# A change to a kernel

A Trainium2 kernel in raw Bass for eight cores. Each change is traced through the code before it is run; then its result is given, and at the end why.

## The inputs

From the reference program:

~~~python
D_MODEL = 1024
BATCH = 1
SEQ = 512
DEPTH = 2
DEC_BATCH = 1
DEC_SEQ = 64
PAST_LEN = 512
CHUNK = 64
N_A_LAYERS = DEPTH // 2
N_B_LAYERS = DEPTH - N_A_LAYERS
MLSTM_HEADS = 8
MLSTM_QK_DIM = D_MODEL // (2 * MLSTM_HEADS)
MLSTM_V_DIM = D_MODEL // MLSTM_HEADS
MLSTM_IN_WIDTH = 2 * MLSTM_HEADS * MLSTM_QK_DIM + MLSTM_HEADS * MLSTM_V_DIM + D_MODEL + 2 * MLSTM_HEADS
GATE_SOFTCAP = 15.0
SB_HEADS = 8
SB_HEAD_DIM = D_MODEL // SB_HEADS
SB_QUERY_BLOCK = 128
D_FF = 2816
CONV_WIDTH = 3
NORM_EPS = 1e-6
NEG_BIG = -1e30
kernel_name = "yoco_mlstm_stickbreaking_convffn_step"
_drawn_inputs = setup_inputs
def setup_inputs(seed: int = 0) -> dict:
    key = jax.random.key(seed)
    ks = jax.random.split(key, 24)
    f32 = jnp.float32
    D = D_MODEL
    def nrm(k, shape, scale):
        return jax.random.normal(k, shape, f32) * scale
    b_gates = jnp.concatenate([nrm(ks[10], (N_A_LAYERS, MLSTM_HEADS), 0.1),
                               3.0 + nrm(ks[11], (N_A_LAYERS, MLSTM_HEADS), 0.1)], axis=-1)
    return {
        'x_prompt': nrm(ks[0], (BATCH, SEQ, D), 1.0),
        'x_sample': nrm(ks[1], (DEC_BATCH, DEC_SEQ, D), 1.0),
        'cache_k': nrm(ks[2], (DEC_BATCH, PAST_LEN, SB_HEADS, SB_HEAD_DIM), 1.0),
        'cache_v': nrm(ks[3], (DEC_BATCH, PAST_LEN, SB_HEADS, SB_HEAD_DIM), 1.0),
        'state_mlstm_c': nrm(ks[4], (N_A_LAYERS, DEC_BATCH, MLSTM_HEADS, MLSTM_QK_DIM, MLSTM_V_DIM), 0.1),
        'state_mlstm_n': nrm(ks[5], (N_A_LAYERS, DEC_BATCH, MLSTM_HEADS, MLSTM_QK_DIM), 0.1),
        'state_mlstm_m': nrm(ks[6], (N_A_LAYERS, DEC_BATCH, MLSTM_HEADS), 0.5),
        'state_ffn_conv': nrm(ks[7], (DEPTH, DEC_BATCH, CONV_WIDTH - 1, D_FF), 1.0),
        'g_mix_norm': 1.0 + nrm(ks[8], (DEPTH, D), 0.02),
        'w_mlstm_in': nrm(ks[9], (N_A_LAYERS, D, MLSTM_IN_WIDTH), D ** -0.5),
        'b_mlstm_gates': b_gates,
        'g_mlstm_out': 1.0 + nrm(ks[12], (N_A_LAYERS, D), 0.02),
        'w_mlstm_out': nrm(ks[13], (N_A_LAYERS, D, D), D ** -0.5),
        'g_kv_norm': 1.0 + nrm(ks[14], (D,), 0.02),
        'w_kv': nrm(ks[15], (D, 2 * D), D ** -0.5),
        'w_sb_q': nrm(ks[16], (N_B_LAYERS, D, D), D ** -0.5),
        'w_sb_o': nrm(ks[17], (N_B_LAYERS, D, D), D ** -0.5),
        'g_ffn_norm': 1.0 + nrm(ks[18], (DEPTH, D), 0.02),
        'w_ffn_up': nrm(ks[19], (DEPTH, D, 2 * D_FF), D ** -0.5),
        'w_ffn_conv': nrm(ks[20], (DEPTH, CONV_WIDTH, D_FF), CONV_WIDTH ** -0.5),
        'b_ffn_conv': nrm(ks[21], (DEPTH, D_FF), 0.02),
        'w_ffn_down': nrm(ks[22], (DEPTH, D_FF, D), D_FF ** -0.5),
        'g_final': 1.0 + nrm(ks[23], (D,), 0.02),
    }
def setup_inputs(seed=0):
    import zlib
    import numpy as np
    out = dict(_drawn_inputs(seed))
    spreads = {}
    factors = {'state_mlstm_n': 64.0,
     'state_mlstm_m': 3.321,
     'g_mlstm_out': 4.769,
     'g_kv_norm': 8.239,
     'b_ffn_conv': 4.036,
     'g_final': 24.25,
     'cache_k': 10.779,
     'g_ffn_norm': 2.749}
    for name, (base, spread) in spreads.items():
        noise = np.random.default_rng([zlib.crc32(name.encode()), seed]).standard_normal(out[name].shape)
        drawn = base * np.exp(spread * noise) if base else spread * noise
        out[name] = __import__('jax').numpy.asarray(drawn.astype(out[name].dtype))
    for name, factor in factors.items():
        out[name] = (out[name] * factor).astype(out[name].dtype)
    return out
~~~

## The kernel

This version passes the check below. Parts that the changes do not touch are left out, as marked.

~~~python
import numpy as np
import concourse.bass as bass
import concourse.mybir as mybir
from contextlib import ExitStack
P = 128
D, KT = 1024, 8
NT, OLD = 512, 384
W = 128
TS, PAST = 64, 512
HEAD = 62
OWN = 65
SHARE = W - TS
H, PAIRS, DK, DV, DH = 8, 4, 64, 128, 128
DA = DV + 1
FF, FT = 2816, 22
EPS, CAP, NEG_BIG, REACH = 1e-6, 15.0, -1e30, 104.0
GEM_MAX = 16.0
G_LI, G_LF, G_ROWS = 0, 32, 40
R_RESUME, R_PADDED, R_RESTART, R_STATE, R_OTHER, ROWS = 0, 1, 2, 3, 4, 5
CORES = 8
GROUPS, GH = 2, 4
GN = GH * W
WINDOWS = (0, 126, 252, 378)
EARLIER = len(WINDOWS)
LAST = OLD
EXT = OLD + NT
RUNS = (("A", LAST), ("B", 0)) + tuple(("A", w) for w in WINDOWS) + (("A", LAST), ("B", 1))
FAST_RUNS = 2
C_MIXA, C_OUT, C_FFNA, C_KV, C_MIXB, C_FFNB = 0, 8, 16, 24, 32, 40
C_CONV = 48
C_PREV = C_CONV + 2 * 4 * FT
C_ALL = C_PREV + 2 * 2 * FT
OFF_K, OFF_V, OFF_Q, OFF_O, OFF_OUT = 0, 4, 12, 16, 24
OFF_FFN = 32
FG, LAG = FT // 2, 2
LATE = FG - 2
def ffn_blocks():
    seq = []
    for g in range(FG + LAG):
        if g < FG:
            seq += [("up", g, j) for j in range(4)]
        if g >= LAG:
            seq += [("down", 2 * (g - LAG)), ("down", 2 * (g - LAG) + 1)]
    return seq
FFN_BLOCKS = ffn_blocks()
def ffn_block_splits(what):
    return what[0] == "up" or what[1] % 2 == 0
def splits_ahead_of(g):
    return 4 * min(g, FG) + max(0, min(g - LAG, FG))
FFN_SPLITS = splits_ahead_of(FG + LAG)
OFF_KA = OFF_FFN + len(FFN_BLOCKS)
# ... lines 52 to 58 stand in the diff
WARM = 14
SPLIT_AT = (1, 3, 5)
NUM_HEADS = ((0, 1, 2), (3, 4, 5), (6, 7))
ACT = mybir.ActivationFunctionType
ALU = mybir.AluOpType
AX = mybir.AxisListType
F32, F32R, I32 = mybir.dt.float32, mybir.dt.float32r, mybir.dt.int32
LN_EXP = "natural_log_exp_and_others"
def paired(r):
    return r + 1 < len(RUNS) and RUNS[r + 1][0] == "B"
def blocks_of(r):
    if RUNS[r][0] == "B":
        return NB
    return OFF_VA if paired(r) else OFF_VA + H
MASK_CACHE, MASK_LAST, MASKS = EARLIER, EARLIER + 1, EARLIER + 2
def key_tiles(general):
    last = [MASK_CACHE, MASK_LAST]
    return list(range(EARLIER)) + last if general else last
def first_query(tile):
    return W - TS if tile == MASK_CACHE else 0
def plan():
    block, first, use, where, turns, release, fill = 0, {}, {}, [], [0] * BANKS, [], {}
    inside, nxt, held = 0, 0, ()
    for r, (kind, ws) in enumerate(RUNS):
        first[r] = block
        def new(*name, full=True):
            nonlocal nxt
            while nxt % BANKS in held:
                nxt += 1
            bank = nxt % BANKS
            assert (r,) + name not in use
            use[(r,) + name] = len(where)
            where.append((bank, turns[bank]))
            turns[bank] += 1
            nxt += 1
            if full:
# ... lines 95 to 110 left out
        def ffn(k):
# ... lines 112 to 114 left out
            for g in range(FG):
# ... lines 116 to 120 left out
                elif g <= LAG:
# ... lines 122 to 195 left out
        assert block - first[r] == blocks_of(r)
    first[len(RUNS)] = block
    return first, use, where, release, fill
FIRST, USE, WHERE, RELEASE, FILL = plan()
def splits(kind, o):
    if kind == "A" and OFF_K <= o < OFF_Q:
        return True
    at = o - (OFF_FFN if kind == "A" else OFF_FFNB)
    return 0 <= at < len(FFN_BLOCKS) and ffn_block_splits(FFN_BLOCKS[at])
# ... lines 205 to 211 left out
SPLIT = split_order()
SPLIT_BLOCKS = list(SPLIT)
# ... lines 214 to 230 left out
class Steps:
    def __init__(self, eng, sem):
        self.eng, self.sem, self.n = eng, sem, 0
    def link(self, ins):
        self.wait(self.mark(ins))
    def mark(self, ins):
        ins.then_inc(self.sem, 1)
        self.n += 1
        return self.n
    def wait(self, count):
        self.eng.wait_ge(self.sem, count)
def build(nc, A, O):
    ctx = ExitStack()
    with ctx:
        def sb(name, shape, dt=F32, scope=ctx):
            return scope.enter_context(nc.sbuf_tensor(name, shape, dt))
        def sem(name):
            return ctx.enter_context(nc.semaphore(name))
        wraw = sb("wraw", [P, NRAW, D])
        whi, wlo = sb("whi", [P, NSP, D], F32R), sb("wlo", [P, NSP, D], F32R)
# ... lines 251 to 301 left out
        early.close()
        kf = sb("kf", [P, PAIRS, W], scope=load)
        sb("rest2", [P, (KT + NSQ0) * NT - 8 * NT - OLD - 3 * W], scope=load)
        gates = ExitStack()
        rows, nb = sb("rows", [H, ROWS, NT], scope=gates), sb("nb", [H, NT], scope=gates)
        gates.close()
        dec, wb = sb("dec", [P, H, W], scope=gates), sb("wb", [P, H, W], scope=gates)
        kwo = sb("kwo", [P, 3, H * DK], scope=gates)
        gates.close()
        load.close()
        stream.close()
        mix.close()
        late = ExitStack()
        xq = sb("xq", [P, KT, W], scope=late)
        kT, vv = sb("kT", [P, H, W], scope=late), sb("vv", [P, D], scope=late)
        kc, vc = sb("kc", [P, H, W], scope=late), sb("vc", [P, D], scope=late)
        att = ExitStack()
        qb = sb("qb", [P, H, W], scope=att)
        KTS = len(key_tiles(True))
        zc, za = sb("zc", [P, KTS, GN], scope=att), sb("za", [P, KTS, GN], scope=att)
        sp = za
        ah = sb("ah", [P, H, W], scope=att)
        kg, vg = sb("kg", [P, EARLIER, H, W], scope=att), sb("vg", [P, EARLIER, D], scope=att)
        att.close()
        tail = ExitStack()
        xf = sb("xf", [P, KT, 2, W], F32R, tail)
        tok, ytok = sb("tok", [P, 2, 512], scope=tail), sb("ytok", [P, D], scope=tail)
        acc, gel = sb("acc", [P, 2, 2, W], scope=tail), sb("gel", [P, 2, 2, W], scope=tail)
        hid, hb = sb("hid", [P, 3, 2, W], scope=tail), sb("hb", [P, 3, 2, W], F32R, tail)
        xy, y2 = sb("xy", [P, D], scope=tail), sb("y2", [P, D], scope=tail)
        ysq = sb("ysq", [P, 2, 512], scope=tail)
        gfin = sb("gfin", [P, D], scope=tail)
        yst = sb("yst", [P, 8], scope=tail)
        tail.close()
        late.close()
        banks = ctx.enter_context(nc.psum_tensor("banks", [P, BANKS, 512], F32))
# ... lines 338 to 344 stand in the diff
        dve_done, act_done, pool_done = sem("dve_done"), sem("act_done"), sem("pool_done")
        consts_ready, psum_clear, warm_ready = sem("consts_ready"), sem("psum_clear"), sem("warm_ready")
        gain_loaded, half_loaded, half_high, w_halves = sem("gain_loaded"), sem("half_loaded"), sem("half_high"), sem("w_halves")
        par_loaded, win_loaded, gates_loaded = sem("par_loaded"), sem("win_loaded"), sem("gates_loaded")
        x_loaded = [sem(f"x_loaded{m}") for m in range(KT)]
        sq0_ready, sq0_used = sem("sq0_ready"), sem("sq0_used")
        gate_stored, dec_loaded, wb_loaded, dec_masked = sem("gate_stored"), sem("dec_loaded"), sem("wb_loaded"), sem("dec_masked")
        sq_ready, sq_used, rstd_raw = sem("sq_ready"), sem("sq_used"), sem("rstd_raw")
        x_high, x_split, rstd_ready = sem("x_high"), sem("x_split"), sem("rstd_ready")
        xw_ready, xn_ready = sem("xw_ready"), sem("xn_ready")
        xf_high, xf_ready, prev_ready = sem("xf_high"), sem("xf_ready"), sem("prev_ready")
        g_high, g_split = sem("g_high"), sem("g_split")
        gate_act, gate_dve = sem("gate_act"), sem("gate_dve")
        rows_loaded, ones_ready = sem("rows_loaded"), sem("ones_ready")
        kw_ready, dec_shift, dec_ready, qw_ready = sem("kw_ready"), sem("dec_shift"), sem("dec_ready"), sem("qw_ready")
        den_ready, hsq_ready, hvar_ready, inv_ready = sem("den_ready"), sem("hsq_ready"), sem("hvar_ready"), sem("inv_ready")
        tanh_ready, hx_ready = sem("tanh_ready"), sem("hx_ready")
        conv_ready, gelu_ready, hid_ready = sem("conv_ready"), sem("gelu_ready"), sem("hid_ready")
        f_high, f_split, rows_taken = sem("f_high"), sem("f_split"), sem("rows_taken")
        cache_loaded, cache_added = sem("cache_loaded"), sem("cache_added")
        spilled, spill_loaded = sem("spilled"), sem("spill_loaded")
        zc_ready, zc_log, sp_ready = sem("zc_ready"), sem("zc_log"), sem("sp_ready")
        prob_ready = sem("prob_ready")
        flag_ready, y_stat, y_raw, y_ready = sem("flag_ready"), sem("y_stat"), sem("y_raw"), sem("y_ready")
        y_squared = sem("y_squared")
        y_stored, k_stored, tail_stored = sem("y_stored"), sem("k_stored"), sem("tail_stored")
        gbias_scaled, small_loaded, masks_loaded = sem("gbias_scaled"), sem("small_loaded"), sem("masks_loaded")
        q_cleared, gfin_loaded = sem("q_cleared"), sem("gfin_loaded")
        def fb(ap):
            return ap.bitcast(F32)
        def bank(u):
            return banks[:, WHERE[u][0], :]
        def full(eng, u):
            eng.wait_ge(out_full, FILL[u])
        def freed(ins, u):
# ... lines 380 to 385 stand in the diff
                eng.wait_ge(out_full, FILL[n])
            else:
                eng.wait_ge(w_used, n)
        def by_heads(ap, h=GH):
# ... lines 390 to 423 stand in the diff
                run(r)
            eng.wait_ge(flag_ready, 1)
            short = eng.value_load(flag[0:1, 0:1])
            with eng.If(short == 1):
                for r in range(FAST_RUNS, len(RUNS)):
                    run(r)
# ... lines 430 to 443 stand in the diff
                    n = A_NO[r]
                    if r == FAST_RUNS:
                        dma.wait_ge(y_stored, 32)
                        dma.wait_ge(k_stored, 2 * 16)
                        dma.wait_ge(tail_stored, 3 * 16)
                    if n > 1:
                        dma.wait_ge(spilled, 32 * (n - 1))
                    def x_tile(m):
                        dma.dma_start(xraw[:, m, :], A["x"][m, :, ws:ws + NT]).then_inc(x_loaded[m], 16)
# ... lines 453 to 468 stand in the diff
                    load_blocks(r, OFF_V, OFF_Q)
                    dma.dma_start(x[:, :, :], A["x"][:, :, ws + OLD:ws + NT].rearrange("k p t -> p k t")
                                  ).then_inc(win_loaded, 16)
                    load_blocks(r, OFF_Q, blocks_of(r))
                else:
                    load_blocks(r, 0, NB)
                    dma.wait_ge(y_ready, 2 * B_NO[r] + 1)
                    dma.dma_start(O["y"][:, 0:512], y2[:, 0:512]).then_inc(y_stored, 16)
                    dma.wait_ge(y_stored, 32 * (B_NO[r] + 1))
            both_paths(dma, run)
        @block.tensor
        def _(pe):
            mm = nc.tensor.matmul
            tr = nc.tensor.transpose
            def take(u):
                at, turn = WHERE[u]
                if turn:
                    pe.wait_ge(out_free[at], turn)
                return bank(u)
            def ready(b):
# ... lines 489 to 495 stand in the diff
            def stats(r, k, first, end, column=False):
                s = NORMS.squares[r, k]
                out = bank(USE[r, "ms", k]) if first else take(USE[r, "ms", k])
                for m in range(first, end):
                    pe.wait_ge(sq_ready, KT * s + m + 1)
                    if column:
                        ins = mm(out[:, 0:1], sq[:, m % NSQ, :], mean_d[:, 0:1], start=(m == 0), stop=(m == KT - 1))
                    else:
                        ins = mm(out[:, 0:W], mean_d[:, :], sq[:, m % NSQ, :], start=(m == 0), stop=(m == KT - 1))
                    ins.then_inc(out_full if m == KT - 1 else sq_used, 1)
            def lagging_stats(r, k, m):
                if m >= STAT_LAG:
                    stats(r, k, m - STAT_LAG, m - STAT_LAG + 1, True)
            def last_stats(r, k):
                stats(r, k, KT - STAT_LAG, KT, True)
            def roots_by_tokens(u, stat, tiles):
                out = take(u)
                pe.wait_ge(rstd_ready, stat + 1)
                for t in range(tiles):
                    ins = tr(out[:, t * H:(t + 1) * H], rstd[0:H, t * P:(t + 1) * P], ident[0:H, 0:H])
                ins.then_inc(out_full, 1)
            def window_block(b, out, src, n, first=True, last=True, k0=0, wait=None):
                ready(b)
                for k in range(n):
                    if wait is not None:
                        wait(k0 + k)
                    ins = mm(out, wraw[:, b % NRAW, k * P:(k + 1) * P], src[:, k0 + k, :],
                             start=(first and k == 0), stop=(last and k == n - 1))
                return ins
            def whole_block(b, u, src, wait=None):
                window_block(b, take(u)[:, 0:W], src, KT, wait=wait).then_inc(out_full, 1)
            def four_blocks(b, u, src, wait=None, behind_first=None):
                out = take(u)
                for j in range(4):
                    ins = window_block(b + j, out[:, j * W:(j + 1) * W], src, KT, wait=wait if j == 0 else None)
# ... lines 531 to 533 left out
            def values(r, b, parts=(0, 1)):
                for c in parts:
                    out = take(USE[r, "va", c])
                    for g in range(4):
                        at = b + 4 * c + g
                        ready(at)
                        for kk in range(2):
                            k = 2 * g + kk
                            ins = mm(out, xn[:, k, :], wraw[:, at % NRAW, kk * 512:(kk + 1) * 512], start=(k == 0),
                                     stop=(k == KT - 1))
                        ins.then_inc(out_full if g == 3 else w_used, 1)
            def ffn(r, b0, k, y, begin=None):
                base = g_base(r)
                def up(g, j, out):
                    b = b0 + FFN_BLOCKS.index(("up", g, j))
# ... lines 549 to 564 left out
                def down(f, c):
                    b, g = b0 + FFN_BLOCKS.index(("down", f)), f // 2
# ... lines 567 to 570 left out
                    if f % 2:
                        return mm(y[c], hid[:, g % 3, 1, :], wraw[:, b % NRAW, cols], start=False, stop=(f == FT - 1))
# ... lines 573 to 576 left out
                for g in range(FG):
                    out = take(USE[r, "U", g])
                    for j in range(4):
                        up(g, j, out)
# ... lines 581 to 584 left out
                        elif j == 0 and g <= LAG:
                            transposed(g - 1)
                    if g >= LAG:
                        for f in (2 * (g - LAG), 2 * (g - LAG) + 1):
                            down(f, 0)
                            down(f, 1).then_inc(w_used, 1)
                            if f % 2 == 0:
                                transposed(g)
                for f in range(2 * LATE, FT):
                    ins = down(f, 0)
                ins.then_inc(out_full, 1)
                for f in range(2 * LATE, FT):
                    down(f, 1).then_inc(out_full if f == FT - 1 else w_used, 1)
# ... lines 598 to 605 left out
            def run_a(r, ws):
                b0, n = FIRST[r], A_NO[r]
                def token_block(b, outs, g, done, wait=None, behind=None):
                    if b:
                        ready(b)
                    for kk in range(2):
                        k = 2 * g + kk
                        if b == 0:
                            pe.wait_ge(w_halves, kk + 1)
# ... lines 615 to 650 left out
                def gate_columns():
                    out = take(USE[r, "cols"])
                    pe.wait_ge(gate_act, GATE_EXPS * (n + 1))
                    for j, src in enumerate((gold[:, 0:P], gold[:, P:2 * P], gold[:, 2 * P:3 * P], ga[:, OLD:NT], gem[:, :],
                                             gwin[:, :])):
                        ins = tr(out[:, j * H:(j + 1) * H], src, ident[0:H, 0:H])
                    ins.then_inc(out_full, 1)
                between = {(0, 2, 0): own_keys, (0, 3, 0): gate_columns}
                for c in range(2):
                    outs = [take(USE[r, "v", c, t]) for t in range(4)]
                    for g in range(4):
                        token_block(b0 + OFF_V + c * 4 + g, outs, g, g == 3,
                                    behind=lambda kk: between.get((c, g, kk), lambda: None)())
                pe.wait_ge(xw_ready, n + 1)
                four_blocks(b0 + OFF_Q, USE[r, "q"], xn)
# ... lines 666 to 684 left out
                four_blocks(b0 + OFF_O, USE[r, "o", 0], xn)
# ... lines 686 to 697 left out
                four_blocks(b0 + OFF_O + 4, USE[r, "o", 1], xn)
# ... lines 699 to 711 left out
                for m in range(KT):
                    whole_block(b0 + OFF_OUT + m, USE[r, "out", m], hx,
# ... lines 714 to 716 left out
                ffn(r, b0 + OFF_FFN, 1, y)
                out = take(USE[r, "ka", 0])
                for half in range(2):
                    for j in range(4):
                        b = b0 + OFF_KA + j
                        if not half:
                            ready(b)
                        for k in range(4 * half, 4 * half + 4):
                            if j == 0:
                                pe.wait_ge(xn_ready, KT * NORMS.norm[r, 2] + k + 1)
                            ins = mm(out[:, j * W:(j + 1) * W], wraw[:, b % NRAW, k * P:(k + 1) * P], xn[:, k, :],
# ... lines 728 to 730 left out
                        elif j == 0:
                            y_turned(r, 1)
                stats(r, 2, 0, KT)
                four_blocks(b0 + OFF_KA + 4, USE[r, "ka", 1], xn)
                roots_by_tokens(USE[r, "rv"], NORMS.stat[r, 2], 1)
                if not paired(r):
                    values(r, b0 + OFF_VA)
            def run_b(r, general):
# ... lines 739 to 743 left out
                if general:
                    values(r, b0 + OFF_VB)
# ... lines 746 to 766 left out
                def sums(g):
                    pe.wait_ge(sp_ready, zbase + (g + 1) * kts)
                    for k, tile in enumerate(tiles):
# ... lines 770 to 772 left out
                        for l in range(k, kts):
                            src, first_l = sp[:, slot(g, l), :], first_query(tiles[l])
                            tri, stop = neg_tri if l == k else neg_one, l == kts - 1
                            if first_l == q0:
                                ins = mm(out[:, 0:width], tri[:, :], src[:, 0:width], start=(l == k), stop=stop)
                            elif first_l > q0:
                                ins = mm(by_heads(out)[:, :, first_l:W], tri[:, :],
                                         by_heads(src[:, 0:GH * (W - first_l)]), start=False, stop=stop)
                            else:
                                ins = mm(by_heads(out[:, 0:width]), tri[:, :], by_heads(src)[:, :, q0:W], start=False, stop=stop)
# ... lines 783 to 810 left out
                else:
                    values(r, b0 + OFF_VB, (0,))
                    inputs_there()
                    scores(0)
                    scores(1)
                    values(r, b0 + OFF_VB, (1,))
                    sums(0)
                    sums(1)
                    values_there()
                    attend(0)
                    attend(1)
                for m in range(KT):
                    whole_block(b0 + OFF_OB + m, USE[r, "ob", m], ah,
                                wait=(lambda k: copied(pe, USE[r, "av", k // GH])) if m == 0 else None)
                    lagging_stats(r, 0, m)
                y = [take(USE[r, "y", c]) for c in range(2)]
                def x_added():
                    for m in range(KT):
                        copied(pe, USE[r, "ob", m])
                        mm(y[m // 4][:, (m % 4) * P:(m % 4 + 1) * P], x[:, m, :], ident[:, :], start=(m % 4 == 0), stop=False)
                ffn(r, b0 + OFF_FFNB, 0, y, x_added)
            pe.wait_ge(warm_ready, 1)
            pe.wait_ge(psum_clear, 1)
            for _ in range(WARM):
                mm(banks[:, BANKS - 1, 0:P], neg_one[:, :], neg_one[:, :], start=True, stop=True)
            pe.wait_ge(psum_clear, 2)
            def run(r):
                kind, ws = RUNS[r]
                (run_a if kind == "A" else run_b)(r, ws)
            both_paths(pe, run)
        @block.scalar
        def _(act):
            a = nc.scalar.activation
            own = Steps(act, act_done)
            split_to = [0]
            def split_until(end):
                while split_to[0] < end:
                    s = split_to[0]
                    c = SPLIT_BLOCKS[s]
# ... lines 850 to 856 stand in the diff
                    split_to[0] += 1
            def split_half(half):
                cols = slice(half * 512, (half + 1) * 512)
                if half:
                    act.wait_ge(w_loaded[0], 16)
                    split_to[0] = 1
                else:
                    act.wait_ge(half_loaded, 16)
                ins = a(whi[:, 0, cols], wraw[:, 0, cols], ACT.Copy)
                ins.then_inc(w_high if half else half_high, 1)
            def square(s, m, src):
                if m >= NSQ:
                    act.wait_ge(sq_used, 7 * s + m - NSQ + 1)
                elif s and m == 0:
                    act.wait_ge(sq_used, 7 * s)
                a(sq[:, m % NSQ, :], src, ACT.Square).then_inc(sq_ready, 1)
            def inverse_root(u, width):
                act.preload_act_table_set(LN_EXP)
                full(act, u)
                own.link(a(nr[:, 0:width], bank(u)[:, 0:width], ACT.Ln, bias=eps[:, 0:1]))
                a(nr[:, 0:width], nr[:, 0:width], ACT.Exp, scale=-0.5).then_inc(rstd_raw, 1)
            def scaled(m, gain, dst):
                a(dst[:, m, :], x[:, m, :], ACT.Copy, scale=par[:, gain + m:gain + m + 1]).then_inc(xn_ready, 1)
            def high_of_x(r, m, gain_):
                a(xf[:, m, 0, :], x[:, m, :], ACT.Copy, scale=par[:, gain_ + m:gain_ + m + 1]).then_inc(xf_high, 1)
            def ffn(r, layer, s0, b0):
                base = g_base(r)
                bias = C_CONV + layer * 4 * FT + 3 * FT
                for g in range(FG + 1):
                    ahead = s0 + splits_ahead_of(g)
                    end = s0 + FFN_SPLITS
                    split_until(min(ahead + NSP + 1, end))
                    if g:
                        h = g - 1
                        act.wait_ge(conv_ready, base + h + 1)
                        if h > 1:
                            copied(act, USE[r, "T", h - 2])
                        for e in range(2):
                            at = bias + 2 * h + e
                            a(gel[:, h % 2, e, :], acc[:, h % 2, e, :], ACT.Gelu_apprx_tanh, bias=par[:, at:at + 1]
                              ).then_inc(gelu_ready, 1)
                    split_until(min(ahead + NSP + 3, end))
                    if g < FG:
                        u = USE[r, "U", g]
                        if g == 0:
                            act.wait_ge(rstd_ready, NORMS.stat[r, 1 - layer] + 1)
# ... lines 903 to 906 left out
                        split_until(min(ahead + NSP + 4, end))
                    if g:
                        h = g - 1
                        if h > 2:
                            multiplied(act, b0 + FFN_BLOCKS.index(("down", 2 * (h - 3))))
# ... lines 912 to 919 left out
            def run_a(r, ws):
                b0, n = FIRST[r], A_NO[r]
                s0 = SPLIT[b0]
                stat = [None] + [NORMS.squares[r, k] for k in (1, 2)]
                for m in range(KT):
# ... lines 925 to 932 left out
                    elif n and m == 0:
# ... lines 934 to 996 left out
                s1 = SPLIT[b0 + OFF_FFN]
                for m in range(KT):
                    split_until(s1 + min(m + 1, NSP))
# ... lines 1000 to 1003 left out
                ffn(r, 0, s1, b0 + OFF_FFN)
# ... lines 1005 to 1019 left out
            def run_b(r, general):
# ... lines 1021 to 1027 left out
                def softplus(g):
                    for step in range(3):
                        for k, tile in enumerate(tiles):
# ... lines 1031 to 1034 left out
                            elif step == 1:
# ... lines 1036 to 1064 left out
                s1 = SPLIT[FIRST[r] + OFF_FFNB]
                for m in range(KT):
                    split_until(s1 + min(m + 1, NSP))
# ... lines 1068 to 1071 left out
                ffn(r, 1, s1, FIRST[r] + OFF_FFNB)
# ... lines 1073 to 1081 left out
                act.dma_start(O["y"][:, 512:D], y2[:, 512:D]).then_inc(y_stored, 16)
# ... lines 1083 to 1085 left out
            act.wait_ge(gain_loaded, 16)
            both_paths(act, run)
        @block.vector
        def _(dve):
# ... lines 1090 to 1092 left out
            def split_until(end):
                while split_to[0] < end:
# ... lines 1095 to 1100 left out
                    v.tensor_tensor(wlo[:, s % NSP, :], wraw[:, c % NRAW, :], fb(whi[:, s % NSP, :]), ALU.subtract
                                    ).then_inc(w_split, 1)
                    split_to[0] += 1
            def split_half(half):
# ... lines 1105 to 1108 left out
                else:
                    dve.wait_ge(half_high, 1)
                v.tensor_tensor(wlo[:, 0, cols], wraw[:, 0, cols], fb(whi[:, 0, cols]), ALU.subtract).then_inc(w_halves, 1)
                if half:
                    dve.wait_ge(w_halves, 2)
                    dve.sem_inc(w_split, 1)
# ... lines 1115 to 1134 left out
            def taps_of_cache(layer):
                taps, at = C_CONV + layer * 4 * FT, C_PREV + layer * 2 * FT
                old = par[:, at:at + 2 * FT].rearrange("p (f i) -> p f i", i=2)
                tap = [par[:, taps + i * FT:taps + (i + 1) * FT] for i in range(2)]
                own.link(v.tensor_tensor(prev_taps[:, layer, :, 0], old[:, :, 1], tap[1], ALU.mult))
                own.link(v.tensor_tensor(prev_tmp[:, :], old[:, :, 0], tap[0], ALU.mult))
                own.link(v.tensor_tensor(prev_taps[:, layer, :, 0], prev_taps[:, layer, :, 0], prev_tmp[:, :], ALU.add))
                own.link(v.tensor_tensor(prev_taps[:, layer, :, 1], old[:, :, 1], tap[0], ALU.mult))
            def ffn(r, layer, last, s0, b0):
                base = g_base(r)
                taps = C_CONV + layer * 4 * FT
                prev_at = W - TS
                def conv(g):
# ... lines 1148 to 1154 left out
                    if last:
                        own.wait(done)
                        at = slice(prev_at, prev_at + 2)
                        done = own.mark(v.tensor_tensor(c[:, :, at], c[:, :, at], prev_taps[:, layer, 2 * g:2 * g + 2, :], ALU.add))
                        v.tensor_copy(conv_rows[:, layer, 2 * g:2 * g + 2, :], rows_[:, :, W - 2:W]).then_inc(rows_taken, 1)
# ... lines 1160 to 1168 left out
                def hidden(g):
                    u = USE[r, "T", g]
                    if g > 2:
                        multiplied(dve, b0 + FFN_BLOCKS.index(("down", 2 * (g - 3) + 1)))
# ... lines 1173 to 1181 left out
                for g in range(FG + 1):
                    ahead, end = s0 + splits_ahead_of(g), s0 + FFN_SPLITS
                    if g:
                        conv(g - 1)
                    split_until(min(ahead + 5, end))
                    if g:
                        hidden(g - 1)
                    split_until(min(ahead + 8, end - 1))
                    if g:
                        low_of_hidden(g - 1)
            def run_a(r, ws):
                b0, n = FIRST[r], A_NO[r]
                s0 = SPLIT[b0]
# ... lines 1195 to 1223 left out
                if r == 0:
                    dve.wait_ge(par_loaded, 16)
                    v.tensor_scalar(out_half[:, :], par[:, C_OUT:C_OUT + KT], 0.5, None, ALU.mult)
                    for layer in range(2):
                        taps_of_cache(layer)
# ... lines 1229 to 1356 left out
                s1 = SPLIT[b0 + OFF_FFN]
                for m in range(KT):
                    split_until(s1 + min(m, NSP))
# ... lines 1360 to 1362 left out
                ffn(r, 0, ws == LAST, s1, b0 + OFF_FFN)
# ... lines 1364 to 1384 left out
            def run_b(r, general):
# ... lines 1386 to 1415 left out
                def weights(g):
                    for k, tile in enumerate(tiles):
                        u = USE[r, "sum", g, tile]
                        full(dve, u)
                        if not general:
                            q0 = first_query(tile)
                            at = slice(q0, q0 + W - TS)
                            v.tensor_reduce(reach[0:1, g, at], by_heads(bank(u)[0:1, 0:width(tile)])[:, :, 0:W - TS].rearrange(
# ... lines 1424 to 1443 left out
                s1 = SPLIT[FIRST[r] + OFF_FFNB]
                for m in range(KT):
                    split_until(s1 + min(m, NSP))
# ... lines 1447 to 1449 left out
                ffn(r, 1, True, s1, FIRST[r] + OFF_FFNB)
# ... lines 1451 to 1458 left out
                v.tensor_scalar(yst[:, 2:3], yst[:, 0:1], yst[:, 1:2], 1.0 / D, ALU.add, ALU.mult).then_inc(y_stat, 1)
# ... lines 1460 to 1474 left out
            dve.wait_ge(gain_loaded, 16)
            both_paths(dve, run)
        @block.gpsimd
        def _(pool):
# ... lines 1479 to 1483 left out
            for tile, value in ((ident, 0.0), (mean_d, 1.0 / D), (neg_tri, -1.0)):
# ... lines 1485 to 1491 left out
            def run_a(r, ws):
# ... lines 1493 to 1502 left out
                for j, src in enumerate((gneg[:, OLD:NT], gwold[:, :])):
                    pool.dma_start(gate_rows[j].rearrange("o (h t) -> (o h) t", h=H), src).then_inc(gate_stored, 16)
# ... lines 1505 to 1521 left out
                elif not paired(r):
# ... lines 1523 to 1526 left out
            def run_b(r, general):
# ... lines 1528 to 1538 left out
                pool.dma_start(gfin[:, :], A["g_final"].broadcast_to([P, D])).then_inc(gfin_loaded, 16)
# ... lines 1540 to 1548 left out
OUTS = (("y", (P, D)), ("k", (P, H, W)), ("v", (W, D)), ("c", (P, PAIRS, DA)), ("m", (H, 1)), ("conv", (P, 2, FT, 2)))
def program(nc, shapes):
    A = {name: nc.dram_tensor("in_" + name, shape, F32, kind="ExternalInput").ap() for name, shape in shapes}
    O = {name: nc.dram_tensor("out_" + name, shape, F32, kind="ExternalOutput").ap() for name, shape in OUTS}
# ... lines 1553 to 1555 left out
def core_masks(core):
    ends = core_ends()
    sample = core == CORES - 1
    keys, queries = np.arange(P), np.arange(W)
    out = np.full((MASKS, P, W), NEG_BIG, np.float32)
    before = keys[:, None] < queries[None, :]
    if sample:
        real = np.where(keys < HEAD, 0, np.where(keys >= SHARE, 1, -1))
# ... lines 1564 to 1568 left out
    else:
# ... lines 1570 to 1573 left out
        for w, at in enumerate(WINDOWS + (LAST,)):
            place = at + keys
# ... lines 1576 to 1579 left out
        whole = np.full(W, first >= LAST) | ~needed
    slack = np.where(whole, np.float32(NEG_BIG), np.float32(0.0)).astype(np.float32)[None, :]
    return out, slack
def core_rows(core):
    ends = core_ends()
    rows = np.zeros((H, ROWS, EXT), np.float32)
    real = np.zeros(EXT, bool)
    rows[:, R_RESUME] = 1.0
    rows[:, R_STATE] = NEG_BIG
    mask = np.full((P, W), NEG_BIG, np.float32)
    keys = np.arange(W)
    causal = keys[:, None] <= keys[None, :]
    if core == CORES - 1:
# ... lines 1593 to 1598 left out
        part = np.where(keys < HEAD, 0, np.where(keys >= SHARE, 1, -1))
# ... lines 1600 to 1607 left out
def kernel(x_prompt, x_sample, cache_k, cache_v, state_mlstm_c, state_mlstm_n, state_mlstm_m, state_ffn_conv,
           g_mix_norm, w_mlstm_in, b_mlstm_gates, g_mlstm_out, w_mlstm_out,
           g_kv_norm, w_kv, w_sb_q, w_sb_o,
           g_ffn_norm, w_ffn_up, w_ffn_conv, b_ffn_conv, w_ffn_down, g_final):
    import concourse.bacc as bacc
    from concourse.bass_utils import run_bass_kernel_spmd
    (x_prompt, x_sample, cache_k, cache_v, state_mlstm_c, state_mlstm_n, state_mlstm_m, state_ffn_conv,
     g_mix_norm, w_mlstm_in, b_mlstm_gates, g_mlstm_out, w_mlstm_out, g_kv_norm, w_kv, w_sb_q, w_sb_o,
     g_ffn_norm, w_ffn_up, w_ffn_conv, b_ffn_conv, w_ffn_down, g_final) = (np.asarray(v) for v in (
         x_prompt, x_sample, cache_k, cache_v, state_mlstm_c, state_mlstm_n, state_mlstm_m, state_ffn_conv,
         g_mix_norm, w_mlstm_in, b_mlstm_gates, g_mlstm_out, w_mlstm_out, g_kv_norm, w_kv, w_sb_q, w_sb_o,
         g_ffn_norm, w_ffn_up, w_ffn_conv, b_ffn_conv, w_ffn_down, g_final))
    def columns(w):
        k, n = w.shape
        return np.ascontiguousarray(w.reshape(k // P, P, n // P, P).transpose(2, 1, 0, 3).reshape(n // P, P, k))
    def wide(w):
        k, n = w.shape
        return np.ascontiguousarray(w.reshape(k // (2 * P), 2, P, n // 512, 512).transpose(3, 0, 2, 1, 4)
                                    .reshape(n // 512 * (k // (2 * P)), P, 1024))
    def pairs(w):
        return w.reshape(D, 2, FG, 2 * P).transpose(0, 2, 1, 3).reshape(D, 2 * FF)
    def per_dim(v):
        return v.reshape(-1, P).T
    w_in = w_mlstm_in[0]
    cuts = np.cumsum([0, H * DK, H * DK, H * DV, D])
    w_q, w_k, w_v, w_o = (w_in[:, cuts[n]:cuts[n + 1]] for n in range(4))
    w_g = np.zeros((D, G_ROWS), np.float32)
    w_g[:, G_LI:G_LI + H], w_g[:, G_LF:G_LF + H] = w_in[:, cuts[4]:cuts[4] + H], w_in[:, cuts[4] + H:]
    gate_bias = np.zeros((G_ROWS, 1), np.float32)
    gate_bias[G_LI:G_LI + H, 0], gate_bias[G_LF:G_LF + H, 0] = b_mlstm_gates[0, :H], b_mlstm_gates[0, H:]
    shared = {
        "wk": wide(w_k), "wq": columns(w_q), "wo": columns(w_o), "wv": wide(w_v),
        "wg": np.ascontiguousarray(w_g.reshape(KT, P, G_ROWS).transpose(1, 0, 2).reshape(P, KT * G_ROWS)),
        "wout": columns(w_mlstm_out[0]),
        **{f"up{n}": wide(pairs(w_ffn_up[n])) for n in range(2)},
        **{f"down{n}": np.ascontiguousarray(w_ffn_down[n].reshape(FT, P, D)) for n in range(2)},
        "wka": columns(w_kv[:, :D]), "wva": wide(w_kv[:, D:]), "wqb": columns(w_sb_q[0]), "wob": columns(w_sb_o[0]),
# ... lines 1645 to 1650 stand in the diff
        stream = np.zeros((EXT, D), np.float32)
        ck, cv = np.zeros((EARLIER + 1, P, H, P), np.float32), np.zeros((EARLIER + 1, P, D), np.float32)
        c0 = np.zeros((P, PAIRS, DA), np.float32)
        m0 = np.full((H, 1), NEG_BIG, np.float32)
        prev = np.zeros((2, 2, FF), np.float32)
        if sample:
            stream[EXT - W:EXT - W + HEAD], stream[EXT - TS:] = x_prompt[0, :HEAD], x_sample[0]
            for part, tile in enumerate((0, 1, 2, EARLIER)):
                at = slice(part * P, (part + 1) * P)
                ck[tile], cv[tile] = cache_k[0, at].transpose(2, 1, 0), cache_v[0, at].reshape(P, D)
            c0[:, :, 0:DV] = state_mlstm_c[0, 0].reshape(PAIRS, P, DV).transpose(1, 0, 2)
            c0[:, :, DV] = state_mlstm_n[0, 0].reshape(PAIRS, P).T
            m0[:, 0] = state_mlstm_m[0, 0]
            prev[:] = state_ffn_conv[:, 0]
        else:
            stream[EXT - ends[core]:] = x_prompt[0, :ends[core]]
        par = np.zeros((P, C_ALL), np.float32)
        for at, row in ((C_MIXA, g_mix_norm[0]), (C_OUT, g_mlstm_out[0]), (C_FFNA, g_ffn_norm[0]), (C_KV, g_kv_norm),
                        (C_MIXB, g_mix_norm[1]), (C_FFNB, g_ffn_norm[1])):
            par[:, at:at + KT] = per_dim(row)
        for layer in range(2):
            at = C_CONV + layer * 4 * FT
            for i in range(3):
                par[:, at + i * FT:at + (i + 1) * FT] = per_dim(w_ffn_conv[layer, i])
            par[:, at + 3 * FT:at + 4 * FT] = per_dim(b_ffn_conv[layer])
            at = C_PREV + layer * 2 * FT
            par[:, at:at + 2 * FT] = prev[layer].reshape(2, FT, P).transpose(2, 1, 0).reshape(P, 2 * FT)
        masks, slack = core_masks(core)
        rows, mask_a = core_rows(core)
        maps.append({**shared, "x": np.ascontiguousarray(stream.T.reshape(KT, P, EXT)), "rows": rows, "mask_a": mask_a,
                     "cache_k": ck, "cache_v": cv, "c0": c0, "m0": m0, "par": par, "masks": masks, "slack": slack})
    nc = bacc.Bacc("TRN2", target_bir_lowering=False, num_devices=1)
    program(nc, [(name, v.shape) for name, v in maps[0].items()])
    maps = [{"in_" + name: v for name, v in m.items()} for m in maps]
    res = run_bass_kernel_spmd(nc, maps, core_ids=list(range(CORES))).results
    out = [{name: res[c]["out_" + name] for name, _ in OUTS} for c in range(CORES)]
    last, sample = CORES - 2, CORES - 1
    def tokens(rows):
        seen = [HEAD] + ends[:-1]
        return np.concatenate([rows(sample)[:HEAD]] + [rows(c)[W - (ends[c] - seen[c]):] for c in range(CORES - 1)])
    def keys(c):
        return out[c]["k"].transpose(2, 1, 0)
    def values(c):
        return out[c]["v"].reshape(W, H, DH)
    def state(c):
        conv = out[c]["conv"].transpose(1, 3, 2, 0).reshape(2, 1, 2, FF)
        cn = out[c]["c"].transpose(1, 0, 2)
        return (cn[:, :, 0:DV].reshape(1, 1, H, DK, DV), cn[:, :, DV].reshape(1, 1, H, DK), out[c]["m"].reshape(1, 1, H), conv)
# ... lines 1699 to 1701 left out
~~~

## The check

Each version is built for the chip and then run in the instruction-level simulator with its race detector on. The run must end, and the outputs must be finite and agree with the reference within bounds. A version can fail by a data race, a semaphore race, a deadlock, NaN or inf, wrong values, a read of memory that it has not written, or a refusal by the build. The simulator fills memory that was never written with NaN and refuses most reads of bytes that still belong to an earlier tile.

## Change 1, to the kernel above

~~~diff
--- before.py
+++ after.py
@@ -52,7 +52,7 @@
 OFF_VA = OFF_KA + H
 OFF_QB, OFF_VB, OFF_OB, OFF_FFNB = 0, 8, 16, 24
 NB = OFF_FFNB + len(FFN_BLOCKS)
-NRAW, NSP = 13, 4
+NRAW, NSP = 12, 4
 BANKS = 8
 STAT_LAG = 2
 NSQ, NSQ0 = 8, 3
@@ -338,7 +338,7 @@
         spill_k = nc.dram_tensor("spill_k", (EARLIER, P, H * W), F32).ap()
         spill_v = nc.dram_tensor("spill_v", (EARLIER, W, D), F32).ap()
         gate_rows = [nc.dram_tensor(f"gate_rows{j}", (1, H * W), F32).ap() for j in range(2)]
-        w_loaded = [sem(f"w_loaded{s}") for s in range(NRAW)]
+        w_loaded = [sem(f"w_loaded{s}") for s in range(NRAW // 2)]
         w_high, w_split, w_used = sem("w_high"), sem("w_split"), sem("w_used")
         out_full = sem("out_full")
         out_free = [sem(f"out_free{s}") for s in range(BANKS)]
@@ -380,6 +380,17 @@
             ins.then_inc(out_free[WHERE[u][0]], 1)
         def copied(eng, u):
             eng.wait_ge(out_free[WHERE[u][0]], WHERE[u][1] + 1)
+        def loaded(eng, b):
+            pair = b % NRAW // 2
+            if b == 1:
+                eng.wait_ge(w_loaded[0], 32)
+            else:
+                eng.wait_ge(w_loaded[pair], 16 * (b // NRAW + 1) + (16 if pair == 0 else 0))
+        def released(eng, b):
+            if b in SPLIT:
+                eng.wait_ge(w_split, SPLIT[b] + 1)
+            else:
+                multiplied(eng, b)
         def multiplied(eng, b):
             ends, n = RELEASE[b]
             if ends:
@@ -390,34 +401,34 @@
             return ap.rearrange("p (h q) -> p h q", h=h)
         def ffn_src(layer, o):
             what, at, *j = FFN_BLOCKS[o]
-            return A[f"up{layer}"][4 * at + j[0]] if j else A[f"down{layer}"][at]
+            return A[f"up{layer}"][2 * at + j[0] // 2] if j else A[f"down{layer}"][at // 2]
         def block_src(r, o):
             if RUNS[r][0] == "A":
                 if o < OFF_V:
-                    return A["wk"][o], D
+                    return A["wk"][(o) // 2]
                 if o < OFF_Q:
-                    return A["wv"][o - OFF_V], D
+                    return A["wv"][(o - OFF_V) // 2]
                 if o < OFF_O:
-                    return A["wq"][o - OFF_Q], D
+                    return A["wq"][(o - OFF_Q) // 2]
                 if o < OFF_OUT:
-                    return A["wo"][o - OFF_O], D
+                    return A["wo"][(o - OFF_O) // 2]
                 if o < OFF_FFN:
-                    return A["wout"][o - OFF_OUT], D
+                    return A["wout"][(o - OFF_OUT) // 2]
                 if o < OFF_KA:
-                    return ffn_src(0, o - OFF_FFN), D
+                    return ffn_src(0, o - OFF_FFN)
                 if o < OFF_VA:
-                    return A["wka"][o - OFF_KA], D
-                return A["wva"][o - OFF_VA], D
+                    return A["wka"][(o - OFF_KA) // 2]
+                return A["wva"][(o - OFF_VA) // 2]
             if o < OFF_VB:
-                return A["wqb"][o], D
+                return A["wqb"][(o) // 2]
             if not RUNS[r][1]:
                 if o < OFF_OB:
-                    return A["wva"][o - OFF_VB], D
+                    return A["wva"][(o - OFF_VB) // 2]
             elif o < OFF_OB:
-                return A["wva"][o - OFF_VB], D
+                return A["wva"][(o - OFF_VB) // 2]
             if o < OFF_FFNB:
-                return A["wob"][o - OFF_OB], D
-            return ffn_src(1, o - OFF_FFNB), D
+                return A["wob"][(o - OFF_OB) // 2]
+            return ffn_src(1, o - OFF_FFNB)
         block = ctx.enter_context(nc.Block())
         def both_paths(eng, run):
             for r in range(FAST_RUNS):
@@ -430,14 +441,14 @@
         @block.sync
         def _(dma):
             def load_blocks(r, start, end):
-                for o in range(start, end):
+                for o in range(start, end, 2):
                     b = FIRST[r] + o
-                    if b - NRAW in SPLIT:
-                        dma.wait_ge(w_split, SPLIT[b - NRAW] + 1)
-                    elif b >= NRAW:
-                        multiplied(dma, b - NRAW)
-                    src, n = block_src(r, o)
-                    dma.dma_start(wraw[:, b % NRAW, 0:n], src).then_inc(w_loaded[b % NRAW], 16)
+                    assert b % 2 == 0
+                    if b >= NRAW:
+                        released(dma, b - NRAW)
+                        released(dma, b - NRAW + 1)
+                    at = b % NRAW
+                    dma.dma_start(wraw[:, at:at + 2, :], block_src(r, o)).then_inc(w_loaded[at // 2], 16)
             def run(r):
                 kind, ws = RUNS[r]
                 if kind == "A":
@@ -453,16 +464,19 @@
                     x_tile(0)
                     if r == 0:
                         dma.dma_start(gain[:, :], A["par"][:, C_MIXA:C_MIXA + KT]).then_inc(gain_loaded, 16)
-                        dma.dma_start(wraw[:, 0, 0:512], A["wk"][0, :, 0:512]).then_inc(half_loaded, 16)
+                        dma.dma_start(wraw[:, 0, 0:512], A["wk"][0, :, 0, 0:512]).then_inc(half_loaded, 16)
                         x_tile(1)
-                        dma.dma_start(wraw[:, 0, 512:D], A["wk"][0, :, 512:D]).then_inc(w_loaded[0], 16)
+                        dma.dma_start(wraw[:, 0, 512:D], A["wk"][0, :, 0, 512:D]).then_inc(w_loaded[0], 16)
                     else:
-                        load_blocks(r, 0, 1)
+                        load_blocks(r, 0, 2)
                         x_tile(1)
                     for g in range(1, 4):
                         x_tile(2 * g)
                         x_tile(2 * g + 1)
-                        load_blocks(r, g, g + 1)
+                        if r == 0 and g == 1:
+                            dma.dma_start(wraw[:, 1, :], A["wk"][0, :, 1, :]).then_inc(w_loaded[0], 16)
+                        elif g == 2:
+                            load_blocks(r, 2, 4)
                     dma.dma_start(graw[:, :, :], A["wg"].rearrange("p (k c) -> p k c", k=KT)).then_inc(gates_loaded, 16)
                     if r == 0:
                         dma.dma_start(par[:, :], A["par"]).then_inc(par_loaded, 16)
@@ -489,7 +503,7 @@
                 if b in SPLIT:
                     pe.wait_ge(w_split, SPLIT[b] + 1)
                 else:
-                    pe.wait_ge(w_loaded[b % NRAW], 16 * (b // NRAW + 1))
+                    loaded(pe, b)
             def halves(b, cols):
                 s = SPLIT[b] % NSP
                 return whi[:, s, cols], wlo[:, s, cols]
@@ -850,7 +864,7 @@
                     if s == 0:
                         split_half(1)
                         continue
-                    act.wait_ge(w_loaded[c % NRAW], 16 * (c // NRAW + 1))
+                    loaded(act, c)
                     if s >= NSP:
                         multiplied(act, SPLIT_BLOCKS[s - NSP])
                     a(whi[:, s % NSP, :], wraw[:, c % NRAW, :], ACT.Copy).then_inc(w_high, 1)
@@ -1645,6 +1659,9 @@
         "gbias": gate_bias, "g_final": np.ascontiguousarray(g_final.reshape(1, D)),
     }
     ends = core_ends()
+    for name in ("wk", "wv", "wq", "wo", "wout", "wka", "wva", "wqb", "wob", "up0", "up1", "down0", "down1"):
+        n = shared[name].shape[0]
+        shared[name] = np.ascontiguousarray(shared[name].reshape(n // 2, 2, P, D).transpose(0, 2, 1, 3))
     maps = []
     for core in range(CORES):
         sample = core == CORES - 1
~~~

### Trace

1. The diff, hunk by hunk.
 - `NRAW` goes from 13 to 12, so `wraw` has 12 slots of 4 KiB per partition.
 - `w_loaded` becomes `NRAW // 2` = 6 semaphores, one per pair of slots.
 - New `loaded(eng, b)` and `released(eng, b)`.
 - `ffn_src` and `block_src` return a pair, indexed by half the old index, with no length.
 - `load_blocks` steps by 2, waits for two releases and loads two slots with one DMA.
 - The opening loads: block 0 in two halves, block 1 alone (both for `r == 0`), blocks 2 and 3 as a pair.
 - PE `ready` and ACT `split_until` wait through `loaded`.
 - The host regroups thirteen weight arrays to `(n // 2, P, 2, D)`.

2. Shapes. `wide(w_k)` gives 1024/256 = 4 blocks for 512 columns, so `wk` becomes (2, 128, 2, 1024). `up0` has 11 × 4 = 44 blocks, so 22 pairs; `down0` has 22, so 11 pairs. `wq` has 4, so 2 pairs. `wv`, `wo`, `wout`, `wka`, `wva`, `wqb` and `wob` have 8, so 4 pairs. The transpose (0, 2, 1, 3) puts the partition ahead of the pair index, so a pair is [128, 2, 1024], the shape of `wraw[:, at:at + 2, :]`. `A["wk"][0, :, 0, 0:512]` is [128, 512], as its destination is. Each shape closes.

3. Are pairs aligned with the sequence? `OFF_K` to `OFF_FFN` are 0, 4, 12, 16, 24, 32, all even. `FFN_BLOCKS` has 44 + 22 = 66 entries, so `OFF_KA` = 98, `OFF_VA` = 106 and `blocks_of` gives 106 or 114; `NB` = 24 + 66 = 90. Every run thus starts on an even `FIRST`, and `assert b % 2 == 0` holds. In the FFN, ups come in fours and downs in pairs beginning with an even f, so `2 * at + j[0] // 2` is used at j = 0 and 2, and `at // 2` at even f. Group g = 10 has `up` 40..43, pairs 20 and 21, the last of 22; `down` 20 gives pair 10, the last of 11. An even b modulo 12 is at most 10, so `at:at + 2` stays within the 12 slots.

4. Reload order. At b = 12, `released(dma, 0)` and `released(dma, 1)` come first. Blocks 0 to 11 of run 0 are in `SPLIT`, because `OFF_K <= o < OFF_Q`. Block 0's wait is `w_split` ≥ 1, met by `dve.sem_inc(w_split, 1)` after `w_halves` reaches 2; block 1's is `w_split` ≥ 2. Those increments follow the DVE reads of `wraw`, and DVE's subtraction needs ACT's high part. A mixed pair, such as `down` 18 (split) and `down` 19 (not split), gets one wait of each kind: `w_split` and `multiplied`. A middle pair thus has both consumers done before overwriting. `plan` supplies `RELEASE`, whose left-out lines are not altered.

5. Could the shorter ring deadlock? The longest visible simultaneous need is four blocks: the KA halves keep four, and the two `range(2 * LATE, FT)` loops keep `down` 18 to 21. At most two downs of the pair order stand between neighbouring groups. Twelve slots cover that, and the sync queue's waits are on blocks 11 or 12 behind. No cycle shows in the printed lines. The opening for later runs is `load_blocks(r, 0, 2)`, `x_tile(1)`, then tiles 2 to 5, then `load_blocks(r, 2, 4)`; its release waits are on the previous run's final blocks.

6. Counts of `loaded`. For pair 1 and higher, each turn adds 16: block 2 waits 16, block 14 waits 32. For pair 0 the opening has two DMAs on `w_loaded[0]`: the second half of block 0 (+16) and all of block 1 (+16), so 32 after turn 0. Block 12 then waits 16 × 2 + 16 = 48, and block 24 waits 64. The special case `b == 1` waits 32, what the general expression gives as well. The pair's later turns are ordered by step 4, so one +16 is in flight per semaphore there.

7. Who waits on `w_loaded[0]` below 32? `split_half` is not in the diff: for the second half it keeps `act.wait_ge(w_loaded[0], 16)`, then reads `wraw[:, 0, cols]` with cols 512:1024 into `whi`. Before the change, slot 0's semaphore had only that half-block's DMA on it until block 13, which was issued after release. Is this still the only increment that can bring it to 16?

8. The sync queue's order for run 0 is: `x_tile(0)`, `gain`, first half of block 0 on `half_loaded`, `x_tile(1)`, second half on `w_loaded[0]`, then at g = 1 `x_tile(2)`, `x_tile(3)` and `dma.dma_start(wraw[:, 1, :], A["wk"][0, :, 1, :]).then_inc(w_loaded[0], 16)`. `x_tile` holds only a `dma_start`, with its own semaphore. Between the two DMAs on `w_loaded[0]` no wait is printed, and nothing makes the second wait until ACT has passed its wait of 16. Both can be in flight together.

9. Does queue order rescue it? The Trainium skill's DMA page says completion is not FIFO per issuing engine, and that with two DMAs in flight on one semaphore a threshold can be filled by the later one's early engine completions. Both transfers have 128 partitions, so each has 16 engines adding 1. With, say, 10 completions of the half-block and 6 of block 1, the count is 16 while six engines of the half-block have not landed. ACT would then copy stale bytes of columns 512 to 1023. The wait of 16 can be met by different increments. The extra distance in the queue, two x tiles of 256 KiB each, is timing and not an order.

10. Other readers of the opening. DVE's second half in `split_half` follows ACT's `w_high`, so it inherits the same weak wait. ACT's block 1 goes through `loaded(act, 1)` and waits 32, the total of both DMAs, which is sound. Block 0's first half waits `half_loaded` ≥ 16, the sole increment there. `ready` in PE skips block 0 (`if b:`) and uses `w_halves`. The fault is thus confined to that one threshold.

11. Weighing. Shapes, indices, later counts and releases hold. What remains is `act.wait_ge(w_loaded[0], 16)` against two unordered +16 increments, present from the start of run 0 on every schedule as an ambiguity. It could also be reported as the data race it implies on `wraw[:, 0, 512:]`, but the missing order lies in the semaphore, so that is the report to expect first. If the simulator credits the same queue with in-order completion, the version would pass. The forecast is a semaphore race on `w_loaded[0]`.

Verdict before the run: it fails with a semaphore race (chance of passing: 17 in 100).

### Result

The version failed with a semaphore race.

~~~text
SemaphoreRace: Activation (I-11532) waits for semaphore $100 w_loaded0 >= 16, which can be met by SP (I-56) (incremented it to 16) and also by SP (I-59) (incremented it to 32): on hardware the wait may pass after either.
~~~

## Trying a fix

Steps 7 to 9 found this. Activation (I-11532) is `split_half`'s wait for `w_loaded0` >= 16; SP (I-56) loads block 0's second half and SP (I-59) loads block 1. A semaphore for the half alone keeps both loads in flight and makes block 1 the first count.

~~~diff
--- before.py
+++ after.py
@@ -346,4 +346,5 @@
         consts_ready, psum_clear, warm_ready = sem("consts_ready"), sem("psum_clear"), sem("warm_ready")
         gain_loaded, half_loaded, half_high, w_halves = sem("gain_loaded"), sem("half_loaded"), sem("half_high"), sem("w_halves")
+        rest_loaded = sem("rest_loaded")
         par_loaded, win_loaded, gates_loaded = sem("par_loaded"), sem("win_loaded"), sem("gates_loaded")
         x_loaded = [sem(f"x_loaded{m}") for m in range(KT)]
@@ -382,9 +383,5 @@
             eng.wait_ge(out_free[WHERE[u][0]], WHERE[u][1] + 1)
         def loaded(eng, b):
-            pair = b % NRAW // 2
-            if b == 1:
-                eng.wait_ge(w_loaded[0], 32)
-            else:
-                eng.wait_ge(w_loaded[pair], 16 * (b // NRAW + 1) + (16 if pair == 0 else 0))
+            eng.wait_ge(w_loaded[b % NRAW // 2], 16 * (b // NRAW + 1))
         def released(eng, b):
             if b in SPLIT:
@@ -467,5 +464,5 @@
                         dma.dma_start(wraw[:, 0, 0:512], A["wk"][0, :, 0, 0:512]).then_inc(half_loaded, 16)
                         x_tile(1)
-                        dma.dma_start(wraw[:, 0, 512:D], A["wk"][0, :, 0, 512:D]).then_inc(w_loaded[0], 16)
+                        dma.dma_start(wraw[:, 0, 512:D], A["wk"][0, :, 0, 512:D]).then_inc(rest_loaded, 16)
                     else:
                         load_blocks(r, 0, 2)
@@ -873,5 +870,5 @@
                 cols = slice(half * 512, (half + 1) * 512)
                 if half:
-                    act.wait_ge(w_loaded[0], 16)
+                    act.wait_ge(rest_loaded, 16)
                     split_to[0] = 1
                 else:
~~~

`rest_loaded` has one increment, so its wait of 16 has one source. Block 1 now waits for 16 on `w_loaded[0]`, block 12 for 32 and block 24 for 48, one load per turn, each issued after both releases. One semaphore is added where the change removed seven. The risks are a left-out wait that still uses the old pair 0 count, and a later fault of the 12-slot ring that the first report hid. Chance of passing: 86 in 100.

The patched version passed the check.

The run confirms that the patch closes the race and shows no second fault; the patched version was not run on a chip. It cures the fault, gives up neither the split opening nor the paired loads, and adds one semaphore. The forecast's "each issued after both releases" is false for block 1: its opening load passes no `released` call, and only the loads from block 12 on do. No other place to mend shows.

## Why change 1 failed

The Trainium skill's DMA page decides it: completion is not FIFO per issuing engine, so a shared semaphore can be filled by the later transfer's engines. Before the change the same wait was safe: block 1 had `w_loaded[1]`, and block 13, the next load on `w_loaded[0]`, waited for `w_split`. On a chip, ACT could read columns 512 to 1023 before they land (not run).

The trace in hindsight. The forecast was right. Steps 7 to 9 decided it and hold. Recounted, 10 + 6 = 16 leaves six half-block engines outstanding, and an x tile is 256 KiB. Block 12's count was 48 in the failing version and is 32 in the patched version.

One attribution in step 10 is loose: the `if b:` stands in `token_block`, which skips the call to `ready` for block 0; `ready` itself has no such test.

Step 10's claim that DVE's second half follows `w_high` rests on left-out lines. Steps 4 and 5 lean on `split_order`, which is left out, and on `plan`, which is printed only in part. The result settles step 11's doubt whether same-queue completion is credited as in order at this wait: for these two increments on `w_loaded[0]` it is not.

To carry over. When loads are regrouped so that two DMAs share a completion semaphore, recheck every wait on it, including waits outside the diff. A threshold below the sum of the DMAs in flight does not say which one has landed.
